# A change to a kernel

A Trainium2 kernel in Tile. Each change is traced through the code before it is run; then its result is given, and at the end why.

## The inputs

From the reference program:

~~~python
D_MODEL = 1024
BATCH = 1
SEQ = 512
DEPTH = 2
CHUNK = 64
N_EVEN = (DEPTH + 1) // 2
N_ODD = DEPTH // 2
EPS = 1e-6
POOL_WIDTH = D_MODEL // 2
POOL_WINDOWS = (2, 4, 8, 16)
POOL_N_GROUPS = len(POOL_WINDOWS)
POOL_GROUP = POOL_WIDTH // POOL_N_GROUPS
ATT_HEAD_DIM = 64
ATT_HEADS = (D_MODEL // 2) // ATT_HEAD_DIM
ATT_WIDTH = ATT_HEADS * ATT_HEAD_DIM
ATT_PREV_CHUNKS = 8
REL_CLIP = 256
MIX_IN = POOL_WIDTH + 3 * ATT_WIDTH
MIX_OUT = POOL_WIDTH + ATT_WIDTH
SSM_EXPAND = 2
SSM_D_INNER = SSM_EXPAND * D_MODEL
SSM_HEAD_DIM = 64
SSM_HEADS = SSM_D_INNER // SSM_HEAD_DIM
SSM_GROUPS = 8
SSM_HEADS_PER_GROUP = SSM_HEADS // SSM_GROUPS
SSM_D_STATE = 128
SSM_D_CONV = 4
SSM_CONV_DIM = SSM_D_INNER + 2 * SSM_GROUPS * SSM_D_STATE
SSM_IN = SSM_D_INNER + SSM_CONV_DIM + SSM_HEADS
DT_MIN = 0.001
DT_MAX = 0.1
MOE_GROUPS = 4
MOE_EXPERTS_PER_GROUP = 8
MOE_EXPERTS = MOE_GROUPS * MOE_EXPERTS_PER_GROUP
MOE_TOP_K = 2
MOE_D_FF = D_MODEL // 8
N_EVEN_2 = (DEPTH + 1) // 2
def setup_inputs(seed=0):
    out = dict(first_inputs(seed))
    for name, value in second_inputs(seed + 1).items():
        if name != "x":
            out[name + "_2"] = value
    return out
def setup_inputs(seed=0):
    import zlib
    import numpy as np
    out = dict(_drawn_inputs(seed))
    spreads = {}
    factors = {'pool_scale': 3.438,
     'rel_bias': 4.537,
     'ssm_conv_b': 5.634,
     'ssm_norm_w': 2.728,
     'moe_b_group': 6.864,
     'moe_b_expert': 6.677,
     'ev_q_norm_2': 8.0,
     'ev_k_norm_2': 8.0,
     'ev_v_norm_2': 3.865,
     'od_a_re_2': 64.0,
     'od_log_dt_2': 18.171,
     'od_b_re_2': 29.136,
     'od_b_im_2': 28.168,
     'od_c_re_2': 29.672,
     'od_c_im_2': 29.168,
     'ffn_conv_b_2': 3.437,
     'od_a_im_2': 6.325}
    for name, (base, spread) in spreads.items():
        noise = np.random.default_rng([zlib.crc32(name.encode()), seed]).standard_normal(out[name].shape)
        drawn = base * np.exp(spread * noise) if base else spread * noise
        out[name] = __import__('jax').numpy.asarray(drawn.astype(out[name].dtype))
    for name, factor in factors.items():
        out[name] = (out[name] * factor).astype(out[name].dtype)
    return out
~~~

## The kernel

This version passes the check below. Parts that the changes do not touch are left out, as marked.

~~~python
import math
from contextlib import ExitStack
import numpy as np
import concourse.bass as bass
import concourse.tile as tile
from concourse import mybir
F32 = mybir.dt.float32
F32R = mybir.dt.float32r
I32 = mybir.dt.int32
AF = mybir.ActivationFunctionType
ALU = mybir.AluOpType
PSUM = bass.MemoryType.PSUM
DRAM = bass.MemoryType.DRAM
ADD, MUL, SUB, MAX, MIN = ALU.add, ALU.mult, ALU.subtract, ALU.max, ALU.min
T = 512
# ... lines 16 to 35 left out
    at = 0
# ... lines 37 to 109 left out
def _build(ctx, tc, A, out, dbg, upto, cap):
    nc = tc.nc
    V, S, G, PE = nc.vector, nc.scalar, nc.gpsimd, nc.tensor
    def pool(stack, name, **kw):
        return stack.enter_context(tc.tile_pool(name=name, bufs=1, reuse_waits="tile", **kw))
# ... lines 115 to 117 left out
    pp = pool(ctx, "psum", space=PSUM)
    dp = pool(ctx, "dram", space=DRAM)
    def tl(p, shape, tag, bufs=1, dt=F32):
        return p.tile(list(shape), dt, name=tag, tag=tag, bufs=bufs)
# ... lines 122 to 124 left out
    def ps_(tag="ps", bufs=3):
        return tl(pp if tag in ("ps", "pm") else phase["px"], [128, T], tag, bufs)
# ... lines 127 to 144 left out
    before = tl(cp, [128, 128], "before")
    V.tensor_scalar(before, jp, 0.0, None, op0=ALU.is_gt)
# ... lines 147 to 158 left out
    same = tl(cp, [128, 128], "same")
    V.tensor_scalar(same, ji, 0.0, None, op0=ALU.is_equal)
# ... lines 161 to 172 left out
    def split(src, hi, lo, scale=None, eng=V):
        if scale is None:
            S.activation(hi, src, AF.Copy)
            eng.tensor_tensor(lo, src, hi.bitcast(F32), op=SUB)
        else:
            S.activation(hi, src, AF.Copy, scale=scale)
# ... lines 179 to 281 left out
    def sumsq(srcs, scale=None):
# ... lines 283 to 292 left out
        for a in accs:
            sts.append(ps_("pm", 2))
# ... lines 295 to 297 left out
    def rstd_of(st, n=1024.0, eps=EPS, w=4, tag="rs"):
# ... lines 299 to 305 left out
    def bcast(y, tag="rb", bufs=1, p_=None, r=None):
        p = ps_("pm", 2)
# ... lines 308 to 313 left out
        S.activation(r, p, AF.Copy)
# ... lines 315 to 328 left out
    def ada(l, seg, eng, ap, p=None, lag=0):
# ... lines 330 to 343 left out
        st = ps_("pm", 2)
# ... lines 345 to 348 left out
    def ada_now(l, seg, p):
# ... lines 350 to 358 left out
        S.activation(rs, r, AF.Copy)
        st = ps_("pm", 2)
# ... lines 361 to 388 left out
    def v_rows(vT, vt, c):
        p = ps_("pm", 2)
# ... lines 391 to 393 left out
    def attend(ap, c, q):
        qT, kT, vt = q["q"], q["k"], q["vt"]
        sm, pts = {}, {}
        def scores(i, h):
            w = 128 * (i + 1)
            pb = 64 * h
            sp = ps_("pa", 2)
            PE.matmul(sp[:, :w], qT[pb:pb + 64, i * 128:w], kT[pb:pb + 64, :w], start=True, stop=True)
# ... lines 402 to 412 left out
        def turned(i, h):
            w = 128 * (i + 1)
            s = sm.pop((i, h))
            tp = ps_("pm", 2)
# ... lines 417 to 419 left out
            S.activation(pt[:, :w], tp[:, :w], AF.Copy)
# ... lines 421 to 438 left out
    def mixer0(rb, mp):
        with ExitStack() as st:
            phase["px"] = pool(st, "px0", space=PSUM)
# ... lines 442 to 453 left out
            pw = tl(ap, [128, 4, 128], "pw")
            nc.sync.dma_start(pw, A["pool_w"])
# ... lines 456 to 458 left out
            def pooled(g):
                ps = ps_()
                PE.matmul(ps, pw[:, g], ys[g], start=True, stop=True)
                mixed[g] = hl(op, 16, ps, C("psc", g))
            for g in range(4):
                w = 2 << g
                u = f_()
                S.activation(u, flow(acts), AF.Copy)
# ... lines 467 to 490 left out
            def inner(c, q):
                def v_of(p):
                    v = q["v"] = f_()
                    S.activation(v, p, AF.Copy)
                def k_of(p):
                    k = q["k"] = tl(ap, [128, T], "k", 2)
                    S.activation(k, p, AF.Copy)
                def q_of(p):
                    a = q["q"] = tl(ap, [128, T], "q", 2)
                    S.activation(a, p, AF.Copy, scale=0.125)
# ... lines 501 to 551 left out
    def ple_proj(l, p, done, after, later):
# ... lines 553 to 559 left out
        for n in range(8):
# ... lines 561 to 565 left out
            S.activation(t, lin(A[f"w_pp{l}"][n], acts), AF.Copy, scale=0.5)
# ... lines 567 to 571 left out
    def moe_begin(l, mp):
# ... lines 573 to 576 left out
        bq = ps_("pm", 2)
# ... lines 578 to 580 left out
        lp = ps_("pm", 2)
        def feed(c):
            h = f_()
            S.activation(h, xs[c], AF.Copy, scale=mod(l, 4, c))
# ... lines 585 to 587 left out
    def moe(l, mp, lp, br):
        with ExitStack() as st:
            phase["px"] = pool(st, f"pxm{l}", space=PSUM)
# ... lines 591 to 600 left out
            for q in range(2):
# ... lines 602 to 605 left out
                S.activation(shift[:, q * 512:(q + 1) * 512], p, AF.Copy)
            rate = rstd_of(sumsq(xs))
            lT = tl(ep, [128, T], "lT")
            ready = S.activation(lT, lp, AF.Copy)
            lq = ps_("pm", 2)
# ... lines 611 to 616 left out
            def row(i):
                for q in range(2):
                    p = ps_("pm" if q else "pa", 2)
# ... lines 620 to 622 left out
                    S.activation(hr[i][:, q * 512:(q + 1) * 512], p, AF.Copy, scale=rate[:, i:i + 1])
# ... lines 624 to 718 left out
            ready = V.tensor_tensor(Qw, io[:, None, 0:8].to_broadcast([128, 8, 8]), tf[:, :, None].to_broadcast([128, 8, 8]),
# ... lines 720 to 732 left out
            qp = ps_("pm", 2)
# ... lines 734 to 748 left out
            def second(w2, hd, v):
                for q in range(2):
# ... lines 751 to 756 left out
                    if q:
                        S.activation(o, pv, AF.Copy)
# ... lines 759 to 762 left out
            def begin(e, ws=None):
# ... lines 764 to 768 left out
                S.activation(hh, win, AF.Copy)
# ... lines 770 to 789 left out
            def turned(hd):
                p = ps_("pm", 2)
                PE.transpose(p[:, 0:128], hd, ident)
                ht = tl(ep, [128, 128], "ht", 2)
                S.activation(ht, p[:, 0:128], AF.Copy)
                return ht
            ws = weights(A["w_ex"][l, 0])
            for t in range(8):
# ... lines 798 to 801 left out
                for q in range(2):
                    p = ps_("pm" if q else "pa", 2)
# ... lines 804 to 806 left out
                    if q:
                        S.activation(o, pv, AF.Copy)
# ... lines 809 to 874 left out
            for q in range(2):
                for t in range(8):
                    p = ps_("pa" if t % 2 else "pm", 2)
# ... lines 878 to 882 left out
                    else:
                        g = half(rows, t)
                        if t % 2:
                            S.activation(g, p, AF.Copy, scale=w)
# ... lines 887 to 897 left out
            st_, m, parts = ps_("pm", 2), 8 if l else 4, []
# ... lines 899 to 961 left out
    def mixer1(mp):
        with ExitStack() as st:
            phase["px"] = pool(st, "px1", space=PSUM)
# ... lines 965 to 975 left out
            tp = ps_("pm", 2)
# ... lines 977 to 987 left out
            cp_ = ps_("pm", 2)
            PE.matmul(cp_[:, :128], upto_m, l1, start=True, stop=True)
            V.tensor_copy(dr[:, :, 1], cp_[:, :128].rearrange("p (i h) -> p i h", i=4))
            tp = ps_("pm", 2)
# ... lines 992 to 999 left out
            def conv(ci, ps):
                c = tl(ap, [128, T], "cv", 7)
                S.activation(c, ps, AF.Identity, scale=hw[:, 3, ci:ci + 1], bias=hw[:, 4, ci:ci + 1])
                for d in (1, 2, 3):
                    V.scalar_tensor_tensor(c[:, d:], ps[:, :T - d], hw[:, 3 - d, ci:ci + 1], c[:, d:], op0=MUL, op1=ADD)
# ... lines 1005 to 1014 left out
            def inner(g):
                q = {}
                for n, ci in enumerate((16 + g, 24 + g, 2 * g, 2 * g + 1)):
                    ps = flow(acts)
                    yield q
                    q["BCXY"[n]] = conv(ci, ps)
            def turn_b(g, q):
                bp = ps_("pm", 2)
# ... lines 1023 to 1026 left out
            def turn_x(g, q):
                xd = q["xd"] = tl(ap, [128, 4, 4, 64], "xd", 1)
                for i in range(4):
                    xp = ps_("pm", 2)
# ... lines 1031 to 1043 left out
            def recur(g, q):
# ... lines 1045 to 1083 left out
                for i in range(4):
# ... lines 1085 to 1087 left out
                    if i < 3:
                        sp = ps_("pm", 2)[:, :256]
# ... lines 1090 to 1122 left out
            def project(g0, n, between=None, last=False):
# ... lines 1124 to 1173 left out
    w_d = tl(dp, [128, 32, 2, 128], "w_d")
# ... lines 1175 to 1177 left out
    def s5_factors(op, ap):
# ... lines 1179 to 1190 left out
            for c in parts:
                V.scalar_tensor_tensor(r, kf, -c, r, op0=MUL, op1=ADD)
        def series(o, z, cs):
            V.tensor_scalar(o, z, cs[-1], cs[-2], op0=MUL, op1=ADD)
            for c in cs[-3::-1]:
                V.tensor_tensor(o, o, z, op=MUL)
                V.tensor_scalar(o, o, c, None, op0=ADD)
        def exp_of(o, z):
            V.tensor_scalar(z, z, -87.0, 88.0, op0=MAX, op1=MIN)
            reduce(z, math.log(2.0), (0.693359375, -2.1219444e-4))
            series(o, z, [1.0 / math.factorial(n) for n in range(11)])
            V.tensor_scalar(ki, kf, 127.0, 8388608.0, op0=ADD, op1=MUL)
            V.tensor_tensor(o, o, ki.bitcast(F32), op=MUL)
        dt = n_("s_dt")
        exp_of(dt, od[:, 2])
        mag, ph = n_("s_mag", p=op), n_("s_ph")
        tt(ph, lr, dt, MUL)
        exp_of(mag, ph)
        tt(ph, li, dt, MUL)
        reduce(ph, math.pi / 2, (1.5703125, 4.8351287841796875e-4, 3.139164786504813e-7))
        sn, cn = n_("s_sn"), n_("s_cn")
        tt(q2, ph, ph, MUL)
        series(sn, q2, [(-1.0) ** n / math.factorial(2 * n + 1) for n in range(8)])
        tt(sn, sn, ph, MUL)
        series(cn, q2, [(-1.0) ** n / math.factorial(2 * n) for n in range(9)])
        V.tensor_scalar(ki, ki, 3, None, op0=ALU.bitwise_and)
        V.tensor_copy(kf, ki)
        ec, es = n_("s_ec"), n_("s_es")
        for e, n in ((ec, 0.0), (es, 1.0)):
            V.tensor_scalar(e, kf, n, None, op0=ALU.is_equal)
            V.tensor_scalar(q, kf, n + 2.0, None, op0=ALU.is_equal)
            tt(e, e, q, SUB)
        pw = n_("s_pw", (128, 32, 9, 2), op)
        uc, us = n_("s_uc", p=op), n_("s_us", p=op)
        tt(uc, cn, ec, MUL)
        tt(q, sn, es, MUL)
        tt(uc, uc, q, SUB)
        tt(us, sn, ec, MUL)
        tt(q, cn, es, MUL)
        tt(us, us, q, ADD)
        ar, ai = n_("s_ar"), n_("s_ai")
        tt(ar, uc, mag, MUL)
        tt(ai, us, mag, MUL)
        den, t = n_("s_den"), n_("s_t")
        tt(den, lr, lr, MUL)
        tt(t, li, li, MUL)
        tt(den, den, t, ADD)
        V.reciprocal(den, den)
        nr, cr, ci = n_("s_nr"), n_("s_cr", p=op), n_("s_ci", p=op)
        V.tensor_scalar(nr, ar, -1.0, None, op0=ADD)
        tt(cr, nr, lr, MUL)
        tt(t, ai, li, MUL)
        tt(cr, cr, t, ADD)
        tt(cr, cr, den, MUL)
        tt(ci, ai, lr, MUL)
        tt(t, nr, li, MUL)
        tt(ci, ci, t, SUB)
        tt(ci, ci, den, MUL)
        V.memset(pw[:, :, 0, 0], 1.0)
        V.memset(pw[:, :, 0, 1], 0.0)
        for m in range(1, 9):
            p0, p1 = pw[:, :, m - 1, 0], pw[:, :, m - 1, 1]
            tt(pw[:, :, m, 0], p0, ar, MUL)
            tt(t, p1, ai, MUL)
            tt(pw[:, :, m, 0], pw[:, :, m, 0], t, SUB)
            tt(pw[:, :, m, 1], p0, ai, MUL)
            tt(t, p1, ar, MUL)
            tt(pw[:, :, m, 1], pw[:, :, m, 1], t, ADD)
        pr = n_("s_pr", (128, 32, 8, 2), op)
        for m in range(8):
            V.tensor_copy(pr[:, :, 7 - m], pw[:, :, m])
        for _ in range(3):
            tt(mag, mag, mag, MUL)
            tt(q, us, us, MUL)
            tt(us, uc, us, MUL)
            tt(us, us, us, ADD)
            tt(uc, uc, uc, MUL)
            tt(uc, uc, q, SUB)
        z = n_("s_z", (128, 112))
        V.memset(z, 0.0)
# ... lines 1271 to 1277 stand in the diff
            gq = slice(4 * q, 4 * q + 4)
            om = tl(ap, [128, 4, 4, 16], "s_om", 2)
            G.dma_start(om, A["od_m"][:, :, gq])
            x = tl(ap, [128, 4, 9, 16], "s_x")
            def cmul(re, im, pr, pi_, mr, mi, x, nmi=None):
                tt(re, pr, mr, MUL)
                tt(x, pi_, mi, MUL)
                tt(re, re, x, SUB)
                tt(im, pr, mi if nmi is None else nmi, MUL)
                tt(x, pi_, mr, MUL)
                tt(im, im, x, ADD if nmi is None else SUB)
            def wide(a, shape):
                return a[:, :, :, None].to_broadcast(shape)
            bf = tl(ap, [128, 144], "s_bb", 2)
            G.memset(bf[:, 128:], 0.0)
            bb = bf[:, 0:128].rearrange("p (a e c) -> p a e c", a=2, e=4)
            xb = tl(ap, [128, 4, 16], "s_xb")
            csh = [128, 4, 16]
            cmul(bb[:, 0], bb[:, 1], cr[:, gq, None].to_broadcast(csh), ci[:, gq, None].to_broadcast(csh),
                 om[:, 0], om[:, 1], xb)
            gsh, vsh = [128, 4, 8, 16], [128, 4, 9, 16]
            gr, gi_ = tl(ap, [128, 4, 16, 8], "s_gr", 2), tl(ap, [128, 4, 16, 8], "s_gi", 2)
            cmul(gr.rearrange("p g c l -> p g l c"), gi_.rearrange("p g c l -> p g l c"), wide(pb[:, gq, :, 0], gsh), wide(pb[:, gq, :, 1], gsh),
                 bb[:, 0, :, None, :].to_broadcast(gsh), bb[:, 1, :, None, :].to_broadcast(gsh), x[:, :, 0:8])
            vr, vi = tl(ap, vsh, "s_vr", 2), tl(ap, vsh, "s_vi", 2)
            G.tensor_scalar(xb, om[:, 3], -1.0, 0.0, op0=MUL, op1=ADD)
            cmul(vr, vi, wide(pw[:, gq, :, 0], vsh), wide(pw[:, gq, :, 1], vsh),
                 om[:, 2, :, None, :].to_broadcast(vsh), om[:, 3, :, None, :].to_broadcast(vsh), x,
                 xb[:, :, None, :].to_broadcast(vsh))
            for a, v in ((0, vr), (1, vi)):
                G.dma_start(v_d[:, gq, a].rearrange("p g (m c) -> p g m c", c=16), v[:, :, 1:9])
            tb = tl(ap, [128, 3, 4, 64], "s_tab")
            xt = x.rearrange("p a b c -> p (a b c)").rearrange("p (a c) -> p a c", a=4)
            G.tensor_copy(tb[:, 0, :, 0], uc[:, gq])
            G.tensor_copy(tb[:, 1, :, 0], us[:, gq])
            for b in range(6):
                n = 1 << b
                sh = [128, 4, n]
                cmul(tb[:, 0, :, n:2 * n], tb[:, 1, :, n:2 * n], tb[:, 0, :, n - 1:n].to_broadcast(sh),
                     tb[:, 1, :, n - 1:n].to_broadcast(sh), tb[:, 0, :, 0:n], tb[:, 1, :, 0:n], xt[:, :, 0:n])
            G.tensor_copy(tb[:, 2], mag[:, gq, None].to_broadcast([128, 4, 64]))
# ... lines 1319 to 1344 stand in the diff
            yield
    def s5_begin(ap):
        us, U = [], []
        for c in range(8):
            u = tl(ap, [128, 8, 64], f"u{c}")
            V.tensor_scalar(u.rearrange("p t j -> p j t"), xs[c].rearrange("p (j t) -> p j t", t=8), C("nm_1", c), None,
                            op0=MUL)
            nc.sync.dma_start(u_d[8 * c:8 * c + 8].rearrange("g c t j -> (g c) (t j)"), u.rearrange("p t j -> p (t j)"))
            us.append(u)
            if c % 2:
                x = tl(ap, [128, 16, 64], f"U{c // 2}")
                nc.sync.dma_start(x, u_d[8 * c - 8:8 * c + 8].rearrange("g c t j -> (c t) g j"))
                U.append(x)
        return us, U
    def s5_load(wq, q):
        if loaded:
            return loaded.pop(0)
        w = tl(wq, [128, 8, 2, 128], "w5", 4)
        e = nc.sync if q > 1 else G
        e.dma_start(w, w_d[:, 8 * q:8 * q + 8])
        tb = tl(wq, [128, 3, 8, 64], "tab", 2)
        e.dma_start(tb, tab_d[:, :, 8 * q:8 * q + 8])
        return w, tb
    loaded = []
    def mixer3(us, U, wq, hp):
        with ExitStack() as st:
            phase["px"] = pool(st, "px3", space=PSUM)
            ap = pool(st, "mix3")
            bp = pool(st, "s5")
            order = st.enter_context(ExitStack())
            order.enter_context(tc.manual_schedule(engines={mybir.EngineType.PE}))
            acts = []
            y = rstd_of(sumsq(xs))
            yj = tl(ap, [128, 4, 16], "yj")
            V.tensor_tensor(yj, block[:, None, :].to_broadcast([128, 4, 16]), y[:, :, None].to_broadcast([128, 4, 16]), op=MUL)
            rp = ps_("pm", 2)
            PE.matmul(rp[:, 0:64], same, yj.rearrange("p i j -> p (i j)"), start=True, stop=True)
            rj = tl(ap, [128, 64], "rj")
            V.tensor_copy(rj, rp[:, 0:64])
            last = []
            def rates(q):
                with tc.issue_after(last[-1]):
                    for c in (2 * q, 2 * q + 1):
                        G.tensor_tensor(us[c], us[c], rb.rearrange("p (j t) -> p t j", t=8), op=MUL)
            def blocks(q):
                if q:
                    with tc.issue_after(last[-1]) if q > 2 else ExitStack():
                        G.tensor_tensor(U[q], U[q], rj[:, None, :].to_broadcast([128, 16, 64]), op=MUL)
                else:
                    for h in range(2):
                        o = U[q].rearrange("p (b e) j -> p b e j", b=2)[:, :, 4 * h:4 * h + 4]
                        V.tensor_tensor(o, o, rj[:, None, None, :].to_broadcast([128, 2, 4, 64]), op=MUL)
                w, tb = s5_load(wq, q)
                s = []
                for a in range(2):
                    p = ps_("pb", 1) if a and q % 2 else ps_()
                    for e in range(8):
                        for ab in range(2):
                            PE.matmul(p[64 * ab:64 * ab + 64, e * 64:e * 64 + 64], w[:, e, a, 64 * ab:64 * ab + 64],
                                      U[q][:, 8 * ab + e], start=True, stop=True)
                    s.append(p)
                return s, tb
            def states(s, tb, gs=8):
                tr, ti, rr = (tb[:, i].rearrange("p g j -> p (g j)") for i in range(3))
                X = tl(bp, [128, 2, 8, 64], "X", 2)
                V.memset(X[:, :, :, 0:1], 0.0)
                b = [tl(bp, [128, T], f"b{a}", 2) for a in range(2)]
                m = [f_() for a in range(2)]
                for g0 in range(0, 8, gs):
                    c, g = slice(g0 * 64, (g0 + gs) * 64), slice(g0, g0 + gs)
                    for a in range(2):
                        o, n = b[a][:, c], m[a][:, c]
                        V.tensor_tensor(o, s[a][:, c], tr[:, c], op=MUL)
                        V.tensor_tensor(n, s[1 - a][:, c], ti[:, c], op=MUL)
                        V.tensor_tensor(o, o, n, op=SUB if a else ADD)
                        V.tensor_tensor_scan(o, rr[:, c], o, 0.0, op0=MUL, op1=ADD)
                    v = [y.rearrange("p (g j) -> p g j", g=8)[:, g, :63] for y in b + m]
                    for a in range(2):
                        eng = V if a else G
                        eng.tensor_tensor(X[:, a, g, 1:], v[a], tb[:, 0, g, :63], op=MUL)
# ... lines 1425 to 1431 left out
            sides = [slice(64 * ab, 64 * ab + 64) for ab in range(2)]
# ... lines 1433 to 1440 left out
            def outputs(q, tm, v, X):
                o = tl(bp, [128, 8, 8, 16], "o5", 2)
                for e in range(8):
                    if e % 4 == 0:
                        p = ps_("py", 2)
                    for ab in range(2):
                        PE.matmul(p[sides[ab], e % 4 * 128:e % 4 * 128 + 128], U[q][:, 8 * ab + e], tm[:, 8 * ab + e],
                                  start=True, stop=False)
                    for a in range(2):
                        for ab in range(2):
                            PE.matmul(p[sides[ab], e % 4 * 128:e % 4 * 128 + 128], X[sides[ab], a, e],
                                      v[sides[ab], e, a], start=False, stop=(a == 1))
                    if e % 4 == 3:
                        S.activation(o[:, :, e - 3:e + 1].rearrange("p t e c -> p e t c"),
                                     p.rearrange("p (e t c) -> p e t c", e=4, t=8), AF.Copy)
                return o
            def gelus(q, o):
                cs = (2 * q, 2 * q + 1)
                for h in range(2):
                    p = ps_("pm", 2)
                    for t in range(4):
                        PE.transpose(p[:, t * 128:t * 128 + 128], o[:, 4 * h + t].rearrange("p e c -> p (e c)"), ident)
                    for ab, c in enumerate(cs):
                        u = us[c][:, 4 * h:4 * h + 4]
                        V.scalar_tensor_tensor(u, u, C("sd", c), p.rearrange("p (t a j) -> p t a j", t=4, a=2)[:, :, ab],
                                               op0=MUL, op1=ADD)
                for c in cs:
                    y = us[c].rearrange("p t j -> p (t j)")
# ... lines 1469 to 1492 left out
            for n in range(3):
                for a in range(2):
                    early.append(lin(A["w_gl"][8 * a + n][:, :512], acts[:4], last=False,
                                     ps=ps_("pb", 1) if n + a == 3 else ps_("py", 2) if n == 2 or n + a == 2 else None))
# ... lines 1497 to 1504 left out
            ready = iter(early)
            gl = each([A["w_gl"][8 * a + n] for n in range(3, 8) for a in range(2)], acts)
            for n in range(8):
                if n < 3:
                    pa, pb = next(ready), next(ready)
                else:
                    pa, pb = next(gl)[1], next(gl)[1]
                t = f_()
                S.activation(t, pb, AF.Tanh, scale=0.5)
# ... lines 1514 to 1519 left out
    def mixer2(sp, hf):
        with ExitStack() as st:
            phase["px"] = pool(st, "px2", space=PSUM)
# ... lines 1523 to 1543 left out
            def forget():
# ... lines 1545 to 1553 left out
                tp = ps_("pm", 2)
# ... lines 1555 to 1563 left out
                kp = ps_("pm", 2)
# ... lines 1565 to 1572 left out
                tp = ps_("pm", 2)
# ... lines 1574 to 1585 left out
            def inner(c, q):
# ... lines 1587 to 1595 left out
                    q["at"] = V.tensor_tensor(v, p, rb, op=MUL)
# ... lines 1597 to 1600 left out
                st_ = ps_("pm", 2)
# ... lines 1602 to 1607 left out
                S.activation(ye, y[:, :, None].to_broadcast([128, 16, 64]), AF.Copy)
                yield
                yield from vs
            def heads(c, q):
                for a in range(2):
                    p = ps_("pm", 2)
# ... lines 1614 to 1628 left out
                    def bias(i, b=b, bd=bd):
                        r = [(0, 128 * i, b[:, :128 * i])] if i else []
                        return r + [(128 * i, 128 * (i + 1), bd[:, i])]
                    q["bias"].append(bias)
                yield
                att = attend(ap, c, q)
                next(att)
                v_rows(q["v"], vt, c)
                yield
                if c == 0:
                    bcast(r12[:, 0:4], r=rb1)
                for _ in att:
                    yield
                    n, o = divmod(after[0], 2)
                    if n < 8 and o == 0:
                        with tc.issue_after(q["at"].ins):
                            V.scalar_tensor_tensor(xs[n], xs[n], C("fin", n), rb1, op0=MUL, op1=MUL)
                    after[0] += 1
                mixed[4 + c] = hl(hp, 8, q["o"])
            ws = tl(ap, [128, 4, 128], "ws")
            nc.scalar.dma_start(ws, A["w_sp"])
            V.tensor_tensor(ws, ws, upto_m[:, None, :].to_broadcast([128, 4, 128]), op=MUL)
            bs = tl(ap, [128, 4, 128], "bs")
            nc.scalar.dma_start(bs, A["b_sp"].partition_broadcast(128))
            def gated(g, q):
                def gelu_of(n):
                    def then(p):
                        t = q[n] = f_()
                        V.tensor_tensor(t, p, rb, op=MUL)
                        S.activation(t, t, AF.Gelu_apprx_tanh)
                    return then
                yield from flowing(acts, gelu_of("v"))
                us = flowing(acts, gelu_of("u"))
                next(us)
                p = ps_("pm", 2)
                for i in range(4):
                    PE.transpose(p[:, i * 128:(i + 1) * 128], q["v"][:, i * 128:(i + 1) * 128], ident)
                s_ = tl(ap, [128, 4], "gs", 2)
                w = f_()
                for i in range(4):
                    S.activation(w[:, i * 128:(i + 1) * 128], p[:, i * 128:(i + 1) * 128], AF.Square,
                                 accum_out=s_[:, i:i + 1])
                r = rstd_of(s_, 128.0, EPS, 4, "rg")
                vr = q["vr"] = f_()
                V.tensor_tensor(vr.rearrange("p (i c) -> p i c", i=4), p.rearrange("p (i c) -> p i c", i=4),
                                r[:, :, None].to_broadcast([128, 4, 128]), op=MUL)
                yield
                yield from us
            def spatial(g, q):
                yield
                sv = ps_("pa", 2)
                for i in range(4):
                    PE.matmul(sv[:, i * 128:(i + 1) * 128], q["vr"][:, i * 128:(i + 1) * 128], ws[:, g], start=True, stop=True)
                y = tl(ap, [128, T], "gy", 2)
                V.scalar_tensor_tensor(y.rearrange("p (i t) -> p i t", i=4), sv.rearrange("p (i t) -> p i t", i=4),
                                       C("vg", g), bs[:, g:g + 1].to_broadcast([128, 4, 128]), op0=MUL, op1=ADD)
                V.tensor_tensor(y, y, q["u"], op=MUL)
                mixed[g] = hl(hp, 8, y)
                yield
            late = [forget()]
            for c in range(8):
                q = {"vt": vt}
                for _ in inner(c, q) if c < 4 else gated(c - 4, q):
                    for t in late:
                        step(t)
                late.append(heads(c, q) if c < 4 else spatial(c - 4, q))
            drain(chain(*late))
            dump("xf", xs)
            s5f = s5_factors(sp, ap)
            for n in range(8):
                p = flow(mixed[4:] + mixed[:4])
                V.tensor_tensor(xs[n], xs[n], p, op=ADD)
                outs.append(hl(hf, 8, xs[n], C("nf_0", n)))
                renewed(n)
            order.close()
        dump("b2m0", xs)
        return s5f, outs
    def ffn(l, op, hf, acts, s5f=None):
        after = []
        with ExitStack() as st:
# ... lines 1709 to 1715 stand in the diff
                for j in range(11 * half, 11 * half + 11):
                    hc = []
                    for a in range(2):
                        n = 22 * a + j
                        t = f_()
                        V.tensor_tensor(t, next(up)[1], rb, op=MUL)
                        c = tl(ap, [128, T], "hc", 3)
                        S.activation(c, t, AF.Identity, scale=C(f"fw{l}2", n), bias=C(f"fb{l}", n))
                        for d in (1, 2):
                            V.scalar_tensor_tensor(c[:, d:], t[:, :T - d], C(f"fw{l}{2 - d}", n), c[:, d:],
                                                   op0=MUL, op1=ADD)
                        hc.append(c)
                    S.activation(hc[0], hc[0], AF.Silu)
                    V.tensor_tensor(hc[0], hc[0], hc[1], op=MUL)
                    act.append(hl(op, 14, hc[0]))
                    if j % 3 == 0:
                        step(sg)
                    if j % 3 == 2 or j == 21:
                        step(sg)
                for n, p in each([A[f"w_fd{l}"][n][:, 1408 * half:1408 * half + 1408] for n in range(8)], act):
                    V.tensor_tensor(xs[n], xs[n], p, op=ADD)
                    if half:
                        after.append(hl(hf, 8, xs[n]))
                        renewed(n)
            drain(sg)
        dump(f"b2f{l}", xs)
        return after
    def ple(l, acts):
        with ExitStack() as st:
            hp = pool(st, f"hp{l}")
            pr = [tl(hp, [128, T], f"pp{n}") for n in range(8)]
            for n in range(8):
                nc.sync.dma_start(pr[n], pp_d[l, n])
            ahead((A[f"w_pg{l}"][0], 1024))
            rb = bcast(rstd_of(sumsq(xs)))
            def join(n, p, cs=slice(0, T)):
                t = f_()[:, cs]
                V.tensor_tensor(t, p, rb[:, cs], op=MUL)
                S.activation(t, t, AF.Tanh, scale=0.5)
                V.scalar_tensor_tensor(t, t, 1.0, pr[n][:, cs], op0=ADD, op1=MUL)
                V.tensor_tensor(xs[n][:, cs], xs[n][:, cs], t, op=ADD)
                if not l:
                    renewed(n, cs)
            for n, p in each([A[f"w_pg{l}"][n] for n in range(7)], acts):
                join(n, p)
            for cs, p in in_halves(A[f"w_pg{l}"][7], acts):
                join(7, p, cs)
        dump(f"b2p{l}", xs)
    with ExitStack() as b1:
        with ExitStack() as st:
            p = pool(st, "ada")
            rb = bcast(rstd_of(sumsq(xs)))
            ada_now(0, 1, p)
            ada_now(0, 0, p)
        with ExitStack() as st:
            mp = pool(st, "moew")
            early = mixer0(rb, mp)
            if upto == "xm0":
                return
            moe(0, mp, *early)
            if upto == "x0":
                return
        with ExitStack() as st:
            mp = pool(st, "moew1")
            early = mixer1(mp)
            if upto == "xm1":
                return
            moe(1, mp, *early)
        if upto == "x1":
            return
    with ExitStack() as b2:
        hf = pool(b2, "hf")
        with ExitStack() as st:
            s5f, acts = mixer2(pool(st, "s5par"), hf)
            if upto == "b2m0":
                return
            acts = ffn(0, pool(st, "of0"), hf, acts, s5f)
        if upto == "b2f0":
            return
        with ExitStack() as st:
# ... lines 1796 to 1825 left out
~~~

## The check

Each version is built for the chip and then run in the instruction-level simulator with its race detector on. The run must end, and the outputs must be finite and agree with the reference within bounds. A version can fail by a data race, a semaphore race, a deadlock, NaN or inf, wrong values, a read of memory that it has not written, or a refusal by the build. The simulator fills memory that was never written with NaN and refuses most reads of bytes that still belong to an earlier tile. Tile gives a tile its slot at its first write; tiles of one tag take their slots in the order in which the code first writes them, while other ready work may be reordered; a deadlock over slots is found when the kernel is built. The race detector takes semaphore waits and drains, with what follows from them, as order. Queue order serves between TensorE's matmuls and transposes, except in the row-tile case below; on another engine it does not order a compute instruction's write after an earlier compute instruction's read, whatever the distance. It also counts as data races, when nothing orders them, two engines on one PSUM bank and 32-partition quadrant, reads included; two matmuls from different row tiles of one tiling mode into one bank and quadrant; and two Pool instructions in which different Q7 cores both read or both write the same 16 partitions, the cores being counted from each operand's start partition. A wait on an engine's compute instruction covers its earlier compute instructions. Most reads of SBUF or PSUM bytes last written under another tensor's name are refused, padding included.

## Change 1, to the kernel above

~~~diff
--- before.py
+++ after.py
@@ -1271,7 +1271,7 @@
         for c in range(8):
             nc.scalar.dma_start(k_d.rearrange("g c m -> (g c) m")[c * 128:(c + 1) * 128, 0:112], z)
         return pw, pr, uc, us, mag, cr, ci
-    def s5_setup(ap, pw, pb, uc, us, mag, cr, ci):
+    def s5_setup(ap, px, pw, pb, uc, us, mag, cr, ci):
         def tt(o, a, b, op):
             G.tensor_tensor(o, a, b, op=op)
         for q in range(8):
@@ -1319,26 +1319,25 @@
             G.memset(tb[:, 2, :, 0:1], 0.0)
             G.dma_start(tab_d[:, :, gq], tb)
             yield
+            w = tl(ap, [128, 4, 2, 128], "s_w", 1)
             for h in range(2):
-                p = ps_("pm", 2)
+                p = tl(px, [128, T], "sw", 2)
                 for g in range(2):
                     for a, m in ((0, gr), (1, gi_)):
                         PE.transpose(p[:, (2 * g + a) * 128:(2 * g + a + 1) * 128],
                                      m[:, 2 * h + g].rearrange("p c l -> p (c l)"), ident)
-                w = tl(ap, [128, 2, 2, 128], "s_w", 1)
-                S.activation(w.rearrange("p g a m -> p (g a m)"), p, AF.Copy)
-                g0 = 4 * q + 2 * h
-                nc.scalar.dma_start(w_d[:, g0:g0 + 2], w)
+                S.activation(w[:, 2 * h:2 * h + 2].rearrange("p g a m -> p (g a m)"), p, AF.Copy)
+            nc.scalar.dma_start(w_d[:, gq], w)
             k = tl(ap, [128, 2, 128], "s_k", 1)
+            p = tl(px, [128, T], "sk", 1)
             for ab in range(2):
-                p = ps_("pm", 2)
                 pr = slice(64 * ab, 64 * ab + 64)
                 for a, m in ((0, vr), (1, vi)):
                     for e in range(4):
-                        PE.matmul(p[32 * e:32 * e + 32, 0:128],
+                        PE.matmul(p[32 * e:32 * e + 32, 128 * ab:128 * ab + 128],
                                   bf[pr, (4 * a + e) * 16:(4 * a + e) * 16 + 32],
                                   m[pr, e, 0:8].rearrange("p m c -> p (m c)"), start=(a == 0), stop=(a == 1))
-                S.activation(k[:, ab], p[:, 0:128], AF.Copy)
+            S.activation(k.rearrange("p a m -> p (a m)"), p[:, 0:256], AF.Copy)
             for e in range(4):
                 g0 = 16 * (q // 2) + 4 * (q % 2) + e
                 nc.scalar.dma_start(k_d[g0:g0 + 9:8, :, 112:240].rearrange("g c m -> c g m"), k[32 * e:32 * e + 16])
@@ -1709,7 +1708,7 @@
             ap = pool(st, f"ff{l}")
             ahead((A[f"w_fu{l}"][0], 1024))
             rb = bcast(rstd_of(sumsq(xs)))
-            sg = s5_setup(pool(st, "s5set"), *s5f) if l == 0 else iter(())
+            sg = s5_setup(pool(st, "s5set"), pool(st, "pxs", space=PSUM), *s5f) if l == 0 else iter(())
             for half in range(2):
                 act = []
                 up = each([A[f"w_fu{l}"][22 * a + j] for j in range(11 * half, 11 * half + 11) for a in range(2)], acts)
~~~

### Trace

1. The hunks, in order.
- Hunk 1: `s5_setup` gains a parameter `px`.
- Hunk 2a: `w` (tag `s_w`, bufs 1) grows from [128,2,2,128] to [128,4,2,128] and moves out of the `h` loop. The transposes' PSUM tile moves from `ps_("pm", 2)` to `px`, tag `sw`, bufs 2. One DMA to `w_d[:, gq]` replaces two.
- Hunk 2b: one PSUM tile `p` (tag `sk`, bufs 1, [128,512] fp32) now serves both `ab` trips. The matmul output columns become `128*ab:128*ab+128`. One `S.activation` over `p[:, 0:256]` replaces the two per-`ab` copies.
- Hunk 3: the call passes `pool(st, "pxs", space=PSUM)` when `l == 0`.

2. Do the arguments line up? The call is `s5_setup(pool(st, "s5set"), pool(st, "pxs", space=PSUM), *s5f)`, and `s5_factors` returns seven values `pw, pr, uc, us, mag, cr, ci`. The signature takes `ap, px` plus seven, so the count is nine on both sides. Both pools live on `st`, and `drain(sg)` runs inside that `with`.

3. Does PSUM have room? A [128,512] fp32 tile is 2048 bytes a partition, one bank of the 8. The pool `pp` holds `ps` with bufs 3 and `pm` with bufs 2, which makes 5 banks. `pxs` adds `sw` 2 and `sk` 1, which makes 3, for a total of 8. `px2` is entered on the `st` of `mixer2` and closes when that function returns, before `ffn`. The diff prints the head of `ffn`, and it opens no phase PSUM pool. The place where `phase` is set up is left out. On the printed lines the total is exactly 8 banks and fits.

4. SBUF: `s_w` goes from 2·2·128·4 = 2048 to 4096 bytes a partition. The total cannot be formed from the printed lines, and the growth is 2 KiB.

5. Is all of `w` written before the DMA reads it? For h=0, `w[:, 0:2]` takes 512 columns from `p`, whose blocks (2g+a) = 0,1,2,3 cover columns 0..511, each written by a transpose. For h=1, `w[:, 2:4]` is filled likewise from the second `sw` slot. The old target was `g0 = 4*q + 2*h`, and the new one is `gq = slice(4*q, 4*q+4)` with `w[:, 2h+g]` going to group 4q+2h+g. For q=0 that is groups 0..3, for q=4 groups 16..19, and for q=7 groups 28..31 of `w_d` [128,32,2,128]. The placement is unchanged and every byte of `w` is written under its own name.

6. Slots for `sw`, `s_w`, `sk`. The `sw` tiles alternate between two slots, and each is released after its one ScalarE copy. `s_w` of trip q+1 is first written after the DMA of trip q releases it, and that DMA needs only the two copies of trip q. `sk` of trip q+1 needs the copy into `k` of trip q. That copy needs the `s_k` slot, which is freed by the four `k_d` DMAs of trip q−1. Every wait points to an earlier trip, so no cycle forms. The transposes use all 128 partitions of `gr`/`gi_`, so they are in a single row tile.

7. Is `p[:, 0:256]` fully written? For each `ab`, e = 0..3 writes partitions 0:32, 32:64, 64:96, 96:128, over columns 0:128 for ab=0 and 128:256 for ab=1. All 128 × 256 elements are covered. The flattening `p a m -> p (a m)` puts columns 128·ab.. into `k[:, ab]`, as before. The last stationary slice, a=1, e=3, is `bf[pr, 112:144]`, whose tail comes from `G.memset(bf[:, 128:], 0.0)`, unchanged.

8. Does the second `start=True` spoil the first sums? The Trainium skill, PSUM — Partial Sum Buffer, states that a first matmul clears the written-bits, not the data, over the whole bank on the quadrants it writes. Program order per quadrant e is:
- ab=0, a=0: start.
- ab=0, a=1: accumulate and stop.
- ab=1, a=0: start.
- ab=1, a=1: accumulate and stop.

In program order the ab=0 group is closed before ab=1 clears the bits, and its data stays readable. Values would be right if the writes land in that order, which is the subject of the next step.

9. Which row tiles write the `sk` bank? The line `pr = slice(64 * ab, 64 * ab + 64)` selects the partitions of both operands, `bf[pr, ...]` and `m[pr, e, 0:8]`. The Trainium skill, TensorE: Matmul & The Clock Gate, says the row position of the tile follows the start partition of the operands in SBUF and the column position follows the output's start partition in PSUM. The trips work out as follows.
- ab=0: K = 64 from partition 0, so row tile 0, with column tile 32e.
- ab=1: K = 64 from partition 64, so row tile 64, with the same column tiles.

Both trips have the same tile shape, 64 rows by 32 columns, so they share one tiling mode. For e=0 both write quadrant 0 of the one `sk` bank, the first at columns 0:128 and the second at 128:256, and the same holds for e=1,2,3.

10. Is anything between them besides queue order? In the old code each `ab` took its own `ps_("pm", 2)` tile, so the two row tiles wrote either different banks or a reused slot guarded by the ScalarE copy, which itself waited on the ab=0 matmuls. That allocation and that copy are both removed from the loop. On TensorE the last ab=0 matmul (a=1, e=3) is now followed by the first ab=1 matmul (a=0, e=0).

The ab=1 operands `bf`, `vr`, `vi` come from GpSimd instructions. The matmuls of ab=0 already needed those instructions, since each `cmul` writes all 128 partitions. A wait on them therefore says nothing about the ab=0 matmuls having finished. Tile gives two TensorE instructions on one PSUM tile queue order only, and the check states that queue order does not serve across row tiles.

The Trainium skill, PSUM — Partial Sum Buffer, warns that different row tiles may not use one bank at the same time, that software must synchronise them, and that a different address in the same bank and quadrant still collides. The disjoint columns therefore do not close the question. This is a bank and quadrant conflict between two row tiles with no wait or drain between them.

11. Could interleaved work supply the order? The stretch from the transposes through the `k_d` DMAs lies between two `yield`s, so no `ffn` instruction is traced between the `ab` trips. The scheduler may place other ready matmuls there. An order would arise only if such a matmul waited, directly or through other engines' instructions, on a TensorE instruction at or after the ab=0 matmuls. No printed line forces that, and it would have to happen on all eight trips of q.

12. The `k_d` stores `k[32*e:32*e+16]` to `k_d[g0:g0+9:8, :, 112:240]` are unchanged, and they now follow one copy that covers both halves of `k`. The ScalarE read of `p` depends on all sixteen matmuls as an ordinary cross-engine dependency.

13. Weighing. The build should go through, as PSUM comes to exactly 8 banks; a refusal for space stays possible only through lines that are left out. Reads are covered, slots form no cycle, and the accumulation flags are sound in program order. The fault that the printed lines do show is at q=0 in `ffn(0, ...)`, where the row tile 64 matmuls write the same `sk` bank and quadrants as the row tile 0 matmuls with only queue order between them. The forecast is a data race reported as a PSUM bank conflict, ahead of any wrong value it might cause.

Verdict before the run: it fails with a data race (chance of passing: 6 in 100).

### Result

The version failed with a data race.

~~~text
PsumBankConflict: PSUM bank conflict (core 0): PE WRITE(sk_15876) and the earlier PE WRITE(sk_15876) both use PSUM bank 7, partitions 0-31, and nothing orders them: the earlier instruction is PE instruction #6971 and engine PE is only synchronized with PE instructions through #6910. PSUM collision: two Tensor Engine matmuls from different row tiles (stationary operands at SBUF partitions 0 and 64, tiling mode 64x32) write the same PSUM bank quadrant (partitions 0-31 and 0-31) without ordering. The PE array runs different row tiles of one tiling mode concurrently; on trn2 this is NRT error 1004 (PSUM_COLLISION) at 4 or more fp32 columns per matmul and silently wrong sums at 1-2 columns.
Prior Instruction I-15881 :  PE Matmult wait:S[Pool_49]>=213 out=[dt.float32@sk_15876_set:[[512, 32], [1, 128]]] in=[dt.float32@s_vi_15649_set:[[576, 64], [1, 128]], dt.float32@s_bb_15631_set+64:[[144, 64], [1, 32]]] start_tensor_calc=False stop_tensor_calc=True tile_size=(64, 32) tile_position=(0, 0) 
Current Instruction I-15885 :  PE Matmult out=[dt.float32@sk_15876_set+128:[[512, 32], [1, 128]]] in=[dt.float32@s_vr_15648_set+36864:[[576, 64], [1, 128]], dt.float32@s_bb_15631_set+9216:[[144, 64], [1, 32]]] start_tensor_calc=True stop_tensor_calc=False tile_size=(64, 32) tile_position=(64, 0) 
~~~

## Trying a fix

Steps 9 and 10 found it: the message's PE pair on bank 7, partitions 0-31, comprises ab=0's a=1, e=0 matmul at tile_position (0, 0) and ab=1's first at (64, 0). Restoring a copy per `ab`, and slot reuse behind it, supplies the missing PE-to-ScalarE-to-PE order.

~~~diff
--- before.py
+++ after.py
@@ -1330,6 +1330,6 @@
             nc.scalar.dma_start(w_d[:, gq], w)
             k = tl(ap, [128, 2, 128], "s_k", 1)
-            p = tl(px, [128, T], "sk", 1)
             for ab in range(2):
+                p = tl(px, [128, T], "sk", 1)
                 pr = slice(64 * ab, 64 * ab + 64)
                 for a, m in ((0, vr), (1, vi)):
@@ -1338,5 +1338,5 @@
                                   bf[pr, (4 * a + e) * 16:(4 * a + e) * 16 + 32],
                                   m[pr, e, 0:8].rearrange("p m c -> p (m c)"), start=(a == 0), stop=(a == 1))
-            S.activation(k.rearrange("p a m -> p (a m)"), p[:, 0:256], AF.Copy)
+                S.activation(k[:, ab], p[:, 128 * ab:128 * ab + 128], AF.Copy)
             for e in range(4):
                 g0 = 16 * (q // 2) + 4 * (q % 2) + e
~~~

With one `sk` slot, the ab=1 tile waits for the ab=0 copy, which waits for every ab=0 matmul; the next trip's ab=0 likewise follows the ab=1 copy. PSUM stays at 8 banks on printed lines, and each copy reads only written columns. The wait between the halves points to earlier work, so no slot cycle appears. The private pool and single `w_d` store stay. A hidden later fault remains the main risk. Chance of passing: 88 in 100.

The patched version passed the check.

The pass confirms that a private `sk` tile and a copy per `ab` cure the fault; the patched version was not run on a chip. The slot's reuse supplies real order between the row tiles, and the enlarged `w`, its single store and the pool `pxs` stay. Given up are the one `sk` tile for both halves and the merged copy. No run tested either hunk alone.

## Why change 1 failed

The rule is the one that step 10 cites: different row tiles of one tiling mode may not write one bank and quadrant without synchronisation, even at different columns. Before the change, a separate `ps_("pm", 2)` tile for each `ab` protected these lines: two live tiles hold different banks, and a reused slot waits for the copy out of it.

A chip can meet this fault too: the message gives error 1004 at 4 or more fp32 columns per matmul when the writes overlap, and these write 128.

The trace in hindsight. Steps 9 and 10 decided the case and hold. Steps 3 and 4 rested on left-out lines. The run reached the simulator, so the 3 + 2 + 2 + 1 = 8 banks and the 4096-byte `s_w` fit, and no slot deadlock arose at build. The doubt in step 11 is settled for the reported pair: interleaved work supplied no order there.

The patched version keeps the enlarged `w` and the single `w_d[:, gq]` DMA, and its pass supports step 5. The values argued in step 8, with both halves in one live tile, were not run to a comparison: in the patched version each half has its own tile and is copied out before the next half starts.

To carry over. When a change merges per-trip PSUM tiles into one tile at different columns, compute the operands' start partition for each matmul. If two row tiles of one tiling mode write the same bank and quadrant, disjoint columns and TensorE queue order do not protect them.
